# A change to a kernel

A Trainium2 kernel in Tile. Each change is traced through the code before it is run; then its result is given, and at the end why.

## The inputs

From the reference program:

~~~python
D_MODEL = 1024
BATCH = 1
SEQ = 128
DEPTH = 2
DEC_BATCH = 1
DEC_SEQ = 1024
PAST_LEN = 128
GRID_W = 64
HEAD_DIM = 64
N_ATT_HEADS = 4
ATT_WIDTH = N_ATT_HEADS * 2 * HEAD_DIM
N_FOURIER_GROUPS = 4
FOURIER_GROUP_DIM = 64
FOURIER_WIDTH = N_FOURIER_GROUPS * FOURIER_GROUP_DIM
N_GMLP_HEADS = 4
GMLP_HEAD_DIM = 64
GMLP_WIDTH = N_GMLP_HEADS * GMLP_HEAD_DIM
CHUNK = 128
MIX_WIDTH = ATT_WIDTH + FOURIER_WIDTH + GMLP_WIDTH
IN_WIDTH = 4 * ATT_WIDTH + 2 * FOURIER_WIDTH + 3 * GMLP_WIDTH
ROPE_THETA = 10000.0
DEEPNORM_ALPHA = (2.0 * DEPTH) ** 0.25
DEEPNORM_BETA = (8.0 * DEPTH) ** -0.25
LN_EPS = 1e-5
RMS_EPS = 1e-5
BLOCK_Q = 128
kernel_name = 'hybrid_diffattn_fnet_gmlp_flow_step'
_drawn_inputs = setup_inputs
def setup_inputs(seed: int = 0) -> dict:
    key = jax.random.key(seed)
    ks = jax.random.split(key, 20)
    f32 = jnp.float32
    def nrm(k, shape, s):
        return jax.random.normal(k, shape, f32) * s
    return {
        'x_prompt': nrm(ks[0], (BATCH, SEQ, D_MODEL), 1.0),
        'x_sample': nrm(ks[1], (DEC_BATCH, DEC_SEQ, D_MODEL), 1.0),
        'c': nrm(ks[2], (DEC_BATCH, D_MODEL), 1.0),
        'cache_k': nrm(ks[3], (DEC_BATCH, DEPTH, N_ATT_HEADS, PAST_LEN, 2 * HEAD_DIM), 1.0),
        'cache_v': nrm(ks[4], (DEC_BATCH, DEPTH, N_ATT_HEADS, PAST_LEN, 2 * HEAD_DIM), 1.0),
        'c_ctx': nrm(ks[5], (D_MODEL,), 1.0),
        'w_ada': nrm(ks[6], (DEPTH, D_MODEL, 3 * D_MODEL), D_MODEL ** -0.5),
        'b_ada': nrm(ks[7], (DEPTH, 3 * D_MODEL), 0.02),
        'w_in': nrm(ks[8], (DEPTH, D_MODEL, IN_WIDTH), D_MODEL ** -0.5),
        'w_out': nrm(ks[9], (DEPTH, MIX_WIDTH, D_MODEL), DEEPNORM_BETA * MIX_WIDTH ** -0.5),
        'lam_q1': nrm(ks[10], (DEPTH, HEAD_DIM), 0.1),
        'lam_k1': nrm(ks[11], (DEPTH, HEAD_DIM), 0.1),
        'lam_q2': nrm(ks[12], (DEPTH, HEAD_DIM), 0.1),
        'lam_k2': nrm(ks[13], (DEPTH, HEAD_DIM), 0.1),
        'subln_w': 1.0 + nrm(ks[14], (DEPTH, 2 * HEAD_DIM), 0.02),
        'fourier_w': nrm(ks[15], (DEPTH, N_FOURIER_GROUPS, FOURIER_GROUP_DIM, FOURIER_GROUP_DIM), FOURIER_GROUP_DIM ** -0.5),
        'gmlp_ws': nrm(ks[16], (DEPTH, N_GMLP_HEADS, CHUNK, CHUNK), CHUNK ** -0.5),
        'gmlp_bs': nrm(ks[17], (DEPTH, N_GMLP_HEADS, CHUNK), 0.02),
        'ln_g': 1.0 + nrm(ks[18], (DEPTH, D_MODEL), 0.02),
        'ln_b': nrm(ks[19], (DEPTH, D_MODEL), 0.02),
    }
def setup_inputs(seed=0):
    import zlib
    import numpy as np
    out = dict(_drawn_inputs(seed))
    spreads = {}
    factors = {'cache_k': 6.319,
     'cache_v': 5.984,
     'lam_q1': 8.0,
     'lam_k1': 8.0,
     'lam_q2': 5.034,
     'lam_k2': 4.164,
     'subln_w': 8.0,
     'gmlp_bs': 8.0}
    for name, (base, spread) in spreads.items():
        noise = np.random.default_rng([zlib.crc32(name.encode()), seed]).standard_normal(out[name].shape)
        drawn = base * np.exp(spread * noise) if base else spread * noise
        out[name] = __import__('jax').numpy.asarray(drawn.astype(out[name].dtype))
    for name, factor in factors.items():
        out[name] = (out[name] * factor).astype(out[name].dtype)
    return out
~~~

## The kernel

This version passes the check below. Parts that the changes do not touch are left out, as marked.

~~~python
import math
from contextlib import ExitStack
import numpy as np
import concourse.bass as bass
import concourse.tile as tile
from concourse import mybir
from concourse._compat import with_exitstack
F32 = mybir.dt.float32
F32R = mybir.dt.float32r
AF = mybir.ActivationFunctionType
ALU = mybir.AluOpType
AX = mybir.AxisListType
D = 1024
L = 2
H = 4
SEQ_S = 1024
SEQ_P = 128
NT = 9
TOK = 1152
CH = 384
KT = 8
ALPHA = (2.0 * L) ** 0.25
LN_EPS = 1e-5
# ... lines 24 to 35 stand in the diff
H_POOL = ()
# ... lines 37 to 43 stand in the diff
X_BUFS = {"wr": 2, "z": 3, "Q": 2, "sq": 3, "X": 2}
X_TAGS = {n: t for t, names in X_TAGS.items() for n in names}
def f(ap):
    return ap.bitcast(F32)
@with_exitstack
def backbone_step(ctx, tc, xs, xp, cT, w_ada, b_ada, w_in, w_out, ckT, cv, lamv, wf, wsT, bsT,
                  ln_g, ln_b, cst, rope, dft, y_s, y_p, new_k, new_v):
    nc = tc.nc
    pe, dve, act, pool, sp = nc.tensor, nc.vector, nc.scalar, nc.gpsimd, nc.sync
    cp = ctx.enter_context(tc.tile_pool(name="cp", bufs=1))
    hp = ctx.enter_context(tc.tile_pool(name="hp", bufs=1))
    wp = ctx.enter_context(tc.tile_pool(name="wp", bufs=3))
    bp = ctx.enter_context(tc.tile_pool(name="bp", bufs=1))
# ... lines 57 to 66 stand in the diff
        tag = X_TAGS.get(name, "X")
        return wp.tile(list(shape), dt, name=name, tag=tag, bufs=X_BUFS[tag])
    def tB(tag, shape, name, dt=F32R):
        return bp.tile(list(shape), dt, name=name, tag=tag, bufs=2)
    def tR(shape=(128, TOK), name="r", dt=F32):
        return bp.tile(list(shape), dt, name=name, tag="R", bufs=3)
    def tP(shape=(128, TOK), name="p", dt=F32):
        return bp.tile(list(shape), dt, name=name, tag="P", bufs=3)
    def tA(shape=(128, 2, NT, 256), name="a", dt=F32R):
        return bp.tile(list(shape), dt, name=name, tag="A", bufs=1)
    def small(shape, name, bufs=3, dt=F32):
        return st.tile(list(shape), dt, name=name, tag=name, bufs=bufs)
    cs = cp.tile([128, 256], F32, name="cs")
    sp.dma_start(cs, cst[:, 0:256])
    ident, onesm = cs[:, 0:128], cs[:, 128:256]
    rp = cp.tile([128, 2, SEQ_S], F32, name="rp")
    epsr = cp.tile([128, 1], F32, name="epsr")
    halfn = cp.tile([128, 1], F32, name="halfn")
    dve.memset(epsr, RMS_EPS)
    dve.memset(halfn, -0.5)
    sel2 = cp.tile([128, 2, 2], F32, name="sel2")
    dve.memset(sel2, 0.0)
    for c in range(2):
        dve.memset(sel2[:, c, c:c + 1], 1.0)
    csil = cp.tile([128, KT, 2], F32, name="csil")
    cb = tX([128, 34], "cb")
    modT = [cp.tile([128, 2, KT, 2], F32, name=f"modT{l}") for l in range(L)]
    gate_d = dr.tile([L, 2, D], F32, name="gate_d")
    x1_d = [dr.tile([128, D], F32, name=f"x1_{t}") for t in range(NT)]
    mix_d = [dr.tile([128, NT, 6, 128], F32, name=f"mix_{l}") for l in range(L)]
    neglam = cp.tile([128, L], F32, name="neglam")
    subs = cp.tile([128, L], F32, name="subs")
    qps = [cp.tile([128, 2, 128], F32, name=f"qp{i}") for i in range(2)]
    for t in qps:
        pool.memset(t, 0.0)
    def silu_c():
        sp.dma_start(cb, cT)
        c_in = cb[:, 0:16]
        e = tX([128, KT * 2], "gt")
        t = act.activation(e, c_in, AF.Tanh, scale=0.5)
        with tc.issue_after(t.ins):
            act.preload_act_table_set("natural_log_exp_and_others")
        dve.tensor_scalar(e, e, 0.5, 0.5, op0=ALU.mult, op1=ALU.add)
        c2 = csil.rearrange("p k c -> p (k c)")
        dve.tensor_tensor(c2, c_in, e, op=ALU.mult)
    def small_consts():
        lt = tB("K", [128, 512], "lamt", F32)
        sp.dma_start(lt, lamv.partition_broadcast(128))
# ... lines 115 to 117 left out
        dve.tensor_reduce(s, pr.rearrange("p (a d) -> p a d", a=4), axis=AX.X, op=ALU.add)
        act.activation(s, s, AF.Exp)
        for l in range(L):
            dve.scalar_tensor_tensor(neglam[:, l:l + 1], s[:, L + l:L + l + 1], -LAM_INIT[l], s[:, l:l + 1],
                                     op0=ALU.add, op1=ALU.subtract)
            dve.tensor_scalar(subs[:, l:l + 1], cb[:, 32 + l:33 + l], -0.5 * (1.0 - LAM_INIT[l]), None, op0=ALU.mult)
    def mods_bias(l, part):
# ... lines 125 to 133 stand in the diff
        pt = psM((128, KT, 2), "modt")
        for kt in range(KT):
            pe.transpose(pt[:, kt, :], ba[:, kt * 128:(kt + 1) * 128], ident[0:2, 0:2])
        if part == 1:
            dve.tensor_scalar(modT[l][:, 1], pt, 1.0, None, op0=ALU.add)
        else:
            dve.tensor_copy(modT[l][:, 0], pt)
    def mods(l, part):
        acc = [tX([128, D], "macc") for _ in range(2)]
        for kt in range(KT):
            w = tX([128, D], "wada")
            sp.dma_start(w, w_ada[l, kt * 128:(kt + 1) * 128, part * D:(part + 1) * D])
            for c in range(2):
                k = csil[:, kt, c:c + 1]
                if kt == 0:
                    dve.tensor_scalar(acc[c], w, k, None, op0=ALU.mult)
                elif c == 1 and kt in MODS_POOL:
                    act.activation(w, w, AF.Copy, scale=k)
                    pool.tensor_tensor(acc[c], acc[c], w, op=ALU.add)
                else:
# ... lines 154 to 164 stand in the diff
        for i in range(parts):
            dve.bn_stats(bs[:, i], src[:, i * D // parts:(i + 1) * D // parts])
        mv = small([128, 2], "mv")
        dve.bn_aggr(mv, bs)
        rs = small([128, 2], "rs")
        dve.tensor_scalar(rs[:, 0:1], mv[:, 1:2], LN_EPS, None, op0=ALU.add)
        pool.tensor_tensor(rs[:, 1:2], rs[:, 0:1], halfn, op=ALU.pow)
        return mv[:, 0:1], rs[:, 1:2]
    def normalize(dst, src, on_act=False):
        mu, rstd = norm_stats(src)
        if on_act:
            nb = small([128, 1], "nb")
# ... lines 177 to 181 left out
    def load_x0(t):
        if t in (5, 6, 8):
            if t == 6:
                x68.append(tB("K", (128, 2, D), "x0", F32))
            xn = tX((128, D), "x0") if t == 5 else x68[0][:, t // 8]
        else:
            xn = (tR if t % 2 else tP)((128, D), "x0")
        sp.dma_start(xn, xp if t == 8 else xs[t * 128:(t + 1) * 128])
        return xn
    Hc = {}
    def new_h(c):
        Hc[c] = hp.tile([128, 2, KT, CH], F32R, name=f"H{c}", tag=f"H{c}", bufs=1)
# ... lines 194 to 203 stand in the diff
            for j in range(4):
                kt = half * 4 + j
                sc, sh = modT[l][:, 1, kt, cnd:cnd + 1], modT[l][:, 0, kt, cnd:cnd + 1]
                if half == 0 or l:
                    act.activation(h32[:, j], pt[:, j], AF.Identity, bias=sh, scale=sc)
                else:
                    dve.tensor_scalar(h32[:, j], pt[:, j], sc, sh, op0=ALU.mult, op1=ALU.add)
# ... lines 211 to 222 stand in the diff
            for i, xn in enumerate(xs3):
                pe.transpose(pt[:, i * 128:(i + 1) * 128], xn[:, kt * 128:(kt + 1) * 128], ident)
            for cnd, sl in ((0, slice(0, 256 if c == 2 else CH)), (1, slice(256, CH))):
                if cnd == 0 or c == 2:
                    sc, sh = modT[l][:, 1, kt, cnd:cnd + 1], modT[l][:, 0, kt, cnd:cnd + 1]
                    if j and c >= AFF:
                        dve.tensor_scalar(h32[:, j, sl], pt[:, sl], sc, sh, op0=ALU.mult, op1=ALU.add)
                    else:
                        act.activation(h32[:, j, sl], pt[:, sl], AF.Identity, bias=sh, scale=sc)
        ks = slice(2 * kp, 2 * kp + 2)
        hi, lo = Hc[c][:, 0, ks], Hc[c][:, 1, ks]
        act.activation(hi, h32, AF.Copy)
        (pool if c * 4 + kp in H_POOL else dve).tensor_tensor(lo, h32, f(hi), op=ALU.subtract)
    def start(proj):
        raw = [hp.tile([128, 3, KT, 256], F32, name="wa", tag=f"H{c}", bufs=1) for c in (1, 2)]
        raw.append(tA((128, 2, KT, 256), "wa", F32))
# ... lines 239 to 245 stand in the diff
        sel8 = big[:, 4 * CH + KT * 32:]
        dve.memset(c32, 0.0)
        dve.tensor_copy(c32[:, :, 0:2], csil)
        dve.tensor_reduce(sel8, ident.rearrange("p (j q) -> p q j", j=4)[:, 0:2], axis=AX.X, op=ALU.add)
        def project(q):
            for kt in (2 * q, 2 * q + 1):
                for i in range(3):
                    for n, (a, b) in enumerate(((0, 0), (0, 1), (1, 0))):
                        pe.matmul(z[:, i, :CH], lhsT=proj.w[i][:, a, kt, :], rhs=Hc[0][:, b, kt, :],
                                  start=kt == 0 and n == 0, stop=kt == KT - 1 and n == 2)
        for q in range(4):
            cols = slice(q * 256, q * 256 + 256)
            for part in (1, 0):
# ... lines 259 to 269 left out
                acc = psM((128, 256), "macc")
                for e in range(2):
                    for j in range(4):
                        kt = 4 * e + j
                        pe.matmul(acc[32 * j:32 * j + 32], lhsT=c32[:, kt], rhs=w[:, kt], start=e == 0, stop=e == 1,
                                  skip_group_check=True)
                sb = tX([128, 256], "modacc")
                act.activation(sb, acc, AF.Copy)
                pt = psM((128, 2, 2), "modt")
                for j in range(2):
                    pe.matmul(pt[:, j], lhsT=sb[:, j * 128:(j + 1) * 128], rhs=sel8, start=True, stop=True)
# ... lines 281 to 287 stand in the diff
        project(3)
        sp.dma_start(rp, rope)
        for c in (1, 2):
            new_h(c)
        late = []
# ... lines 293 to 299 stand in the diff
            if g:
                g()
        for _ in proj.gen(range(0, 3), together=True, chunks=(1,)):
            pass
# ... lines 304 to 310 stand in the diff
        act.activation(hi, raw, AF.Copy)
        eng.tensor_tensor(lo, raw, f(hi), op=ALU.subtract)
    def load_w128(l, u, name="wraw"):
        w = tW([128, 2, KT, 128], "w128")
# ... lines 315 to 321 left out
    def mm_dims(w, c, late=None):
        z = psM((128, CH), "z")
        n = 0
        for kt in range(KT):
# ... lines 326 to 337 stand in the diff
        for i, t in enumerate(ts):
            c, o = t // 3, (t % 3) * 128
            n = 0
            for kt in range(KT):
# ... lines 342 to 345 left out
                yield 218
            for kt in range(KT):
                pe.matmul(z[:, i, :], lhsT=Hc[c][:, 0, kt, o:o + 128],
                          rhs=w[1][:, kt, :], start=False, stop=kt == KT - 1)
                if kt % 2:
                    yield 218
        return z
    def silu_to(dst, z, tmp):
        act.activation(tmp, z, AF.Exp, scale=-1.0)
        act.activation(tmp, tmp, AF.Ln, bias=1.0)
        act.activation(tmp, tmp, AF.Exp, scale=-1.0)
        dve.tensor_tensor(dst, z, tmp, op=ALU.mult)
    def rotate(z, c, scale, dst, prompt):
        n = CH if c < 2 else 256
        zz = tX([128, CH], "zz")
        sh = tX([128, CH], "sh")
        act.activation(zz, z, AF.Copy, scale=scale)
        if c == 2:
            for dst_p, r in prompt:
                act.activation(dst_p, zz[r, 256:384], AF.Copy)
        sl = slice(c * CH, c * CH + n)
        dve.stream_shuffle(sh[:, :n], zz[:, :n], mask=SWAP)
        pool.tensor_tensor(sh[:, :n], sh[:, :n], rp[:, 1, sl], op=ALU.mult)
        pool.tensor_tensor(zz[:, :n], zz[:, :n], rp[:, 0, sl], op=ALU.mult)
        dst = zz[:, :n] if dst is None else dst[:, sl]
        dve.tensor_tensor(dst, zz[:, :n], sh[:, :n], op=ALU.add)
        return dst
    def split_k(K, sl, src):
        for m, a, b in ((0, 0, 64), (1, 64, 0)):
            act.activation(K[a:a + 64, m, sl], src[a:a + 64], AF.Copy)
            pool.tensor_tensor(K[b:b + 64, m, sl], src[a:a + 64], f(K[a:a + 64, m, sl]), op=ALU.subtract)
    res = {}
    class KUnit:
        def __init__(self, l, h):
            self.u = (l, U_K + h)
            self.l, self.h = l, h
        def begin(self):
            K = self.K = tB("K", [128, 2, TOK], "K")
            kp = self.kp = small([128, 128], "kp", 2)
            kc = tX([128, 128], "kc")
            sp.dma_start(kc, ckT[self.l, self.h])
            split_k(K, slice(SEQ_S, TOK), kc)
            res["k", self.l, self.h] = K, kp
        def chunk(self, c, z):
            r = rotate(z, c, 1.0, None, [(self.kp, slice(0, 128))])
            split_k(self.K, slice(c * CH, c * CH + r.shape[1]), r)
            if c == 2:
                sp.dma_start(new_k[self.l, self.h], self.kp)
    class QUnit:
        def __init__(self, l, h):
            self.u = (l, U_Q + h)
            self.key = ("q", l, h)
        def begin(self):
            self.r, self.p = tR(name="qr"), qps[self.key[2] % 2]
            res[self.key] = self.r, self.p
        def chunk(self, c, z):
            halves = [slice(64 * m, 64 * m + 64) for m in range(2)]
            rotate(z, c, 0.125, self.r, [(self.p[r, m], r) for m, r in enumerate(halves)])
    class VUnit:
        def __init__(self, l, h):
            self.u = (l, U_V + h)
            self.l, self.h = l, h
        def begin(self):
            V = self.V = tB("V", [128, 2, NT, 128], "V")
            self.vp = small([128, 128], "vp", 2)
            vc = tX([128, 128], "vc")
            sp.dma_start(vc, cv[self.l, self.h])
            act.activation(V[:, 0, 8], vc, AF.Copy)
            pool.tensor_tensor(V[:, 1, 8], vc, f(V[:, 0, 8]), op=ALU.subtract)
            res["v", self.l, self.h] = V, self.vp
        def chunk(self, c, z):
            vT = tX([128, CH], "vT")
            act.activation(vT, z, AF.Copy)
            return lambda: self.turn(c, vT)
        def turn(self, c, vT):
            V = self.V
            pt = psM((128, 3, 128), "vt")
            for j in range(3):
                pe.transpose(pt[:, j], vT[:, j * 128:(j + 1) * 128], ident)
            n = 3 if c < 2 else 2
            sl = slice(3 * c, 3 * c + n)
            act.activation(V[:, 0, sl], pt[:, :n], AF.Copy)
            if c == 2:
                act.activation(self.vp, pt[:, 2], AF.Copy)
                sp.dma_start(new_v[self.l, self.h], self.vp)
            dve.tensor_tensor(V[:, 1, sl], pt[:, :n], f(V[:, 0, sl]), op=ALU.subtract)
    class GUnit:
        def __init__(self, l, u, key):
            self.u = (l, u)
            self.key = key
        def begin(self):
# ... lines 437 to 443 stand in the diff
        def load_to(self, i, name="wraw"):
            while self.loaded <= min(i, len(self.units) - 1):
                self.w[self.loaded] = load_w128(*self.units[self.loaded].u, name)
                self.loaded += 1
        def gen(self, which, together=False, chunks=(0, 1, 2)):
            late = None
            for g in ([which] if together else [[i] for i in which]):
# ... lines 451 to 454 left out
                for c in chunks:
                    for i in g:
                        z = yield from mm_dims(self.w[i], c, late)
                        with tc.high_priority(offset=LATE):
                            late = self.units[i].chunk(c, z)
# ... lines 460 to 467 left out
    class Stream:
        def __init__(self, *gens):
            self.gens, self.debt = list(gens), 0.0
        def fill(self, ns):
            self.debt += ns
            while self.gens and self.debt > 0:
                try:
                    self.debt -= next(self.gens[0])
                except StopIteration:
                    self.gens.pop(0)
            if not self.gens:
                self.debt = 0.0
        def until(self, *units):
            while self.gens and not finished.issuperset(units):
                self.debt = 0.0
                self.fill(1)
        def drain(self):
            self.fill(float("inf"))
            self.debt = 0.0
    def softmax_diff(l, p1, p2, zz, name):
        rz = small([128, 2], "rz")
        dve.reciprocal(rz, zz)
        pool.tensor_scalar(p2, p2, rz[:, 1:2], neglam[:, l:l + 1], op0=ALU.mult, op1=ALU.mult)
        return dve.scalar_tensor_tensor(p1, p1, rz[:, 0:1], p2, op0=ALU.mult, op1=ALU.add)
    def square_o(o, n):
# ... lines 493 to 501 stand in the diff
        act.activation(sq[:, :n], sq[:, :n], AF.Exp, scale=-0.5)
        pool.tensor_tensor(m, m, sq[:, :n], op=ALU.mult)
        pool.tensor_tensor(m, m, sq[:, :n], op=ALU.mult)
        pool.tensor_tensor(gs[:, sl], gs[:, sl], sq[:, :n], op=ALU.mult)
        dve.scalar_tensor_tensor(gs[:, sl], m, 3.0, gs[:, sl], op0=ALU.subtract, op1=ALU.mult)
    class Head:
        def __init__(self, l, h):
            self.l, self.h = l, h
            (self.K, self.kp), (self.qr, self.qp) = (res.pop((n, l, h)) for n in "kq")
        def begin_values(self):
            (self.V, self.vp), self.gs = (res.pop((n, self.l, self.h)) for n in "vg")
        def pack(self, p):
            qr, qs = self.qr, slice(p * 256, p * 256 + 256)
            Q = self.Q = tX([128, 3, 256], "Q", F32R)
            act.activation(Q[0:64, 0], qr[0:64, qs], AF.Copy)
            act.activation(Q[64:128, 0], qr[0:64, qs], AF.Copy)
            act.activation(Q[64:128, 1], qr[64:128, qs], AF.Copy)
            act.activation(Q[0:64, 1], qr[64:128, qs], AF.Copy)
            for m in range(2):
# ... lines 521 to 599 stand in the diff
                    hd = Head(l, h)
                    Qn = hd.pack(0)
                if i % 2 == 0:
# ... lines 603 to 646 stand in the diff
        w = load_w256(l, U_U)
        for ts in TG:
            z = yield from mm_tok(w, ts)
            act.activation(ug[:, ts[0]:ts[-1] + 1], z, AF.Copy)
        w = load_w256(l, U_GM)
        for ts in TG:
            z = yield from mm_tok(w, ts)
# ... lines 654 to 656 left out
            sl = ug[:, ts[0]:ts[-1] + 1]
            pool.tensor_tensor(sl, sl, g, op=ALU.mult)
    def local_vm(l):
        vm = res["vm", l] = tB("K", [128, NT, 256], "vm", F32)
        w = load_w256(l, U_VM)
        for ts in TG:
# ... lines 663 to 675 left out
            for i in range(n):
                sl = v[:, i // H, (i % H) * 64:(i % H) * 64 + 64]
# ... lines 678 to 691 left out
    def local_gmlp(l):
        ug, vm = (res.pop((n, l)) for n in ("u", "vm"))
        bs = small([128, H], "bs", 1)
        sp.dma_start(bs, bsT[l])
        vr = tA((128, 2, NT, 256), "vr")
        for j in range(2):
            cj = slice(j * 128, (j + 1) * 128)
            ws = tX([128, 2, 128], "ws")
            sp.dma_start(ws, wsT[l, :, 2 * j:2 * j + 2])
            wsr = tX([128, 2, 2, 128], "wsr", F32R)
            split(wsr[:, 0], wsr[:, 1], ws)
            split(vr[:, 0, :, cj], vr[:, 1, :, cj], vm[:, :, cj], dve if j else pool)
            mg = tP((128, NT, 128), "mg")
            for hh in range(2):
# ... lines 706 to 712 stand in the diff
                                             ug[:, t0:t1, ch], op0=ALU.add, op1=ALU.mult)
                    yield 400
            mt = tP((128, NT, 128), "mt")
            pt = psS((128, 3, 4, 128), "mtt")
            for t in range(NT):
                pe.transpose(pt[:, t // 3, t % 3], mg[:, t], ident)
            act.activation(mt.rearrange("p (a t) k -> p a t k", a=3), pt[:, :, 0:3], AF.Copy)
            sp.dma_start(mix_d[l][:, :, 4 + j, :], mt)
            yield 1000
    def split(hi, lo, src, eng=None):
        act.activation(hi, src, AF.Copy)
        (eng or pool).tensor_tensor(lo, src, f(hi), op=ALU.subtract)
    def fourier_weights(l, j):
        wt = tX([128, 64], "wft")
# ... lines 727 to 733 stand in the diff
            pe.matmul(pw[:, q], lhsT=bds[:, q], rhs=wt, start=True, stop=True)
        for g in range(2):
            r = slice(64 * g, 64 * g + 64)
            dve.tensor_copy(bd[r, :, 64 * g:64 * g + 64], pw[r])
# ... lines 738 to 740 left out
    def fourier_tables(l, eo, tab):
        for hf in range(2):
            raw = tX((128, 2, 512), "tabr")
            sp.dma_start(raw, dft[eo, hf].rearrange("p (a n) -> p a n", a=2))
            sl = slice(2 * hf, 2 * hf + 2)
            split(tab[0][:, sl], tab[1][:, sl], raw, dve if hf else pool)
    PASSES = ((0, 0), (0, 1), (1, 0))
    def fourier_prepare(l):
# ... lines 749 to 765 left out
        ta = tA((128, 2, 4, 512), "taba")
        tab[0] = ta[:, 0], ta[:, 1]
        fourier_tables(l, 0, tab[0])
        res["four", l] = fo, bdr, tab, fp
        yield 0
    def local_fourier(l):
        gsf = [res.pop(("gf", l, j)) for j in range(2)]
        fo, bdr, tab, fp = res.pop(("four", l))
        dftp = tX((128, 256), "dftp")
        sp.dma_start(dftp, cst[:, 512:768])
        for j in range(2):
            cj = slice(j * 128, (j + 1) * 128)
# ... lines 778 to 784 stand in the diff
            dve.tensor_tensor(pq[:, 1], sp_, f(pq[:, 0]), op=ALU.subtract)
            yield 500
            e512 = small([128, 2, 2], "e512", 2, F32R)
            for eo in (1, 0):
                s = psM((128, 2, 256), "dft")
# ... lines 790 to 823 left out
    def load_w_out(l):
# ... lines 825 to 830 left out
        for kt, tg in ((0, "V"), (1, "K"), (7, "V")):
            t = tB(tg, [128, 2, D], "wob")
            load(kt, t[:, 0], t[:, 1])
        h2 = hp.tile([128, 6, D], F32R, name="wo2", tag="H2", bufs=1)
        for i, kt in enumerate((2, 3, 6)):
            load(kt, h2[:, 2 * i], h2[:, 2 * i + 1])
        ta = tA((128, 4, D), "woa")
        for i, kt in enumerate((4, 5)):
# ... lines 839 to 847 left out
    def out_proj(l, wo, mx):
# ... lines 849 to 855 left out
        for t in (0, 1, 2, 3, 4, 5, 8, 6, 7):
# ... lines 857 to 866 left out
            for n in range(nc_):
                z = psM((128, w), "y")
                ns = slice(n * w, (n + 1) * w)
# ... lines 870 to 898 left out
    def projection(l):
        units = []
        for h in range(H):
            units += [KUnit(l, h), VUnit(l, h), QUnit(l, h), GUnit(l, U_G + h, ("g", l, h))]
# ... lines 903 to 906 left out
    for l in range(L):
        if l:
            proj = projection(l)
        fill = Stream(proj.gen(range(0, 3), together=True, chunks=(0, 1, 2) if l else (2,)), proj.gen(range(3, 4 * H)),
                      local_vm(l), local_u(l), local_f(l))
# ... lines 912 to 921 stand in the diff
        fill.gens.append(Units([GUnit(l, U_GF + j, ("gf", l, j)) for j in range(2)]).gen(range(2)))
        fill.fill(1000)
        while fill.gens:
            post.fill(700)
            fill.fill(1500)
        post.drain()
        Hc.clear()
        Stream(local_fourier(l)).drain()
        out_proj(l, load_w_out(l), load_mix(l, 0, first=True))
def _constants():
# ... lines 932 to 946 left out
    for p in range(128):
        ax, half, fr = (p % 64) // 32, (p % 32) // 16, p % 16
# ... lines 949 to 1000 left out
~~~

## The check

Each version is built for the chip and then run in the instruction-level simulator with its race detector on. The run must end, and the outputs must be finite and agree with the reference within bounds. A version can fail by a data race, a semaphore race, a deadlock, NaN or inf, wrong values, a read of memory that it has not written, or a refusal by the build. The simulator fills memory that was never written with NaN and refuses most reads of bytes that still belong to an earlier tile. Tile gives a tile its slot at its first write; tiles of one tag take their slots in the order in which the code first writes them, while other ready work may be reordered; a deadlock over slots is found when the kernel is built.

## Change 1, to the kernel above

~~~diff
--- before.py
+++ after.py
@@ -24,12 +24,11 @@
 RMS_EPS = 1e-5
 LAM_INIT = [0.8 - 0.6 * math.exp(-0.3 * l) for l in range(L)]
 SWAP = [k ^ 16 for k in range(32)]
-PACE = 2
-SHARE = [2, 1.3, 1.7, 0.7, 1.3]
+GAPS = {True: (2600, 1300, 1300, 1900, 200), False: (2600, 1300, 1300, 1000, 0)}
 EARLY, LATE = 200, 0
 MODS_POOL = (1, 4, 7)
 MHEAD = 2
-MFILL = 630
+MFILL = 0.42
 TAIL = 4
 START_X = (1, 2, 0, 0, 0, 0, 0, 6)
 START_W = (0, 0, 1, 2, 0, 0, 0, 0)
@@ -37,7 +36,7 @@
 AFF = 3
 NACT = ()
 NEARLY = 6
-FILL = [1600, 1500, 1500, 2950]
+SCALE = [1.0, 1.0, 1.0, 1.55]
 U_Q, U_K, U_V, U_G, U_F, U_GF, U_U, U_VM, U_GM = 0, 4, 8, 12, 16, 18, 20, 22, 24
 X_TAGS = {"wr": ("wraw", "woraw", "wada", "tabr", "mr", "ba"), "z": ("zz", "sh", "gt", "vT", "gmt", "gmg", "fot", "vs", "bd", "pqp", "ws", "kc", "vc", "modacc"), "Q": ("Q", "bdr", "wsr", "h32"),
           "sq": ("sq", "wft", "dftp", "msq", "bds", "cb", "Pp")}
@@ -57,10 +56,10 @@
     st = ctx.enter_context(tc.tile_pool(name="st", bufs=4))
     ps = ctx.enter_context(tc.tile_pool(name="ps", bufs=1, space=bass.MemoryType.PSUM))
     dr = ctx.enter_context(tc.tile_pool(name="dr", bufs=1, space=bass.MemoryType.DRAM))
-    def psS(shape=(128, 3, 512), name="S"):
-        return ps.tile(list(shape), F32, name=name, tag="S", bufs=2)
+    def psS(shape=(128, 5 * 512), name="S"):
+        return ps.tile(list(shape), F32, name=name, tag="S", bufs=1)
     def psM(shape=(128, 512), name="mm"):
-        return ps.tile(list(shape), F32, name=name, tag="mm", bufs=2)
+        return ps.tile(list(shape), F32, name=name, tag="mm", bufs=3)
     def tW(shape, name="w", dt=F32R):
         return wp.tile(list(shape), dt, name=name, tag="W", bufs=3)
     def tX(shape, name="x", dt=F32):
@@ -125,9 +124,7 @@
         ba = tX([2, D], "ba")
         sp.dma_start(ba, b_ada[l, part * D:(part + 1) * D].partition_broadcast(2))
         return ba
-    def mods_finish(l, part, acc, ba):
-        for n in range(2):
-            dve.tensor_tensor(ba[:, n * 512:(n + 1) * 512], acc[n], ba[:, n * 512:(n + 1) * 512], op=ALU.add)
+    def mods_finish(l, part, ba):
         if part == 2:
             sp.dma_start(gate_d[l], ba)
             return
@@ -154,11 +151,14 @@
                     dve.scalar_tensor_tensor(acc[c], w, k, acc[c], op0=ALU.mult, op1=ALU.add)
             yield 1000
         ba = mods_bias(l, part)
-        mres = psS((2, 2, 512), "mres")
         for n in range(2):
+            ns = slice(n * 512, (n + 1) * 512)
+            mres = psM((2, 512), "mres")
             for c in range(2):
-                pe.matmul(mres[:, n], lhsT=sel2[:, c], rhs=acc[c][:, n * 512:(n + 1) * 512], start=c == 0, stop=c == 1)
-        mods_finish(l, part, [mres[:, n] for n in range(2)], ba)
+                pe.matmul(mres, lhsT=sel2[:, c], rhs=acc[c][:, ns], start=c == 0, stop=c == 1)
+            dve.tensor_tensor(ba[:, ns], mres, ba[:, ns], op=ALU.add)
+            yield 1000
+        mods_finish(l, part, ba)
         yield 1000
     def norm_stats(src, parts=2):
         bs = small([128, 4, 6], "bns", 2)[:, :parts]
@@ -194,10 +194,11 @@
     def make_h(l, t, xn):
         cnd = 1 if t == 8 else 0
         c, o = t // 3, (t % 3) * 128
+        both = psS((128, 2, 4, 128), "xt")
         for half in range(2):
             ks = slice(half * 4, half * 4 + 4)
             h32 = tX([128, 4, 128], "h32")
-            pt = psS((128, 4, 128), "xt")
+            pt = both[:, half]
             for j in range(4):
                 kt = half * 4 + j
                 pe.transpose(pt[:, j, :], xn[:, kt * 128:(kt + 1) * 128], ident)
@@ -211,12 +212,9 @@
             hi, lo = Hc[c][:, 0, ks, o:o + 128], Hc[c][:, 1, ks, o:o + 128]
             act.activation(hi, h32, AF.Copy)
             pool.tensor_tensor(lo, h32, f(hi), op=ALU.subtract)
-    def make_h_pair(l, c, kp, xs3, h32):
-        if c == 1 and kp % 2 == 0:
+    def make_h_pair(l, c, kp, xs3, h32, pts):
+        if c and kp % 2 == 0:
             pts = [psM((128, CH), "xt") for _ in range(2)]
-        else:
-            pt = psS((128, 2, 512), "xt")
-            pts = [pt[:, 0, :CH], pt[:, 1, :CH]]
         for j in range(2):
             kt = 2 * kp + j
             pt = pts[j]
@@ -239,7 +237,8 @@
         raw = [r[:, i] for r in raw for i in range(r.shape[1])]
         xn = []
         new_h(0)
-        z = psS(name="z")
+        z = psS((128, 5, 512), "z")
+        pts = [z[:, 3, :CH], z[:, 4, :CH]]
         big = tB("V", (128, 4 * CH + KT * 32 + 2), "h32", F32)
         h2 = big[:, 0:4 * CH].rearrange("p (a b c) -> p a b c", a=2, b=2)
         c32 = big[:, 4 * CH:4 * CH + KT * 32].rearrange("p (k c) -> p k c", k=KT)
@@ -281,7 +280,7 @@
                 bias = cb[:, 16 + part * KT + 2 * q:18 + part * KT + 2 * q].unsqueeze(2).to_broadcast([128, 2, 2])
                 dve.scalar_tensor_tensor(modT[0][:, part, 2 * q:2 * q + 2], pt, float(part), bias,
                                          op0=ALU.add, op1=ALU.add)
-            make_h_pair(0, 0, q, xn[:3], h2[:, q % 2])
+            make_h_pair(0, 0, q, xn[:3], h2[:, q % 2], pts)
             if q:
                 project(q - 1)
                 proj.units[q - 1].begin()
@@ -293,7 +292,7 @@
         for i in range(NEARLY, 6):
             normalize(xn[i], xn[i], on_act=i + 1 in NACT)
         for kp in range(4):
-            make_h_pair(0, 1, kp, xn[3:6], h2[:, kp % 2])
+            make_h_pair(0, 1, kp, xn[3:6], h2[:, kp % 2], pts)
             if kp < 3:
                 late.append(proj.units[kp].chunk(0, z[:, kp, :CH]))
         for g in late:
@@ -304,7 +303,7 @@
         for i in range(max(NEARLY, 6), 9):
             normalize(xn[i], xn[i], on_act=i + 1 in NACT)
         for kp in range(4):
-            make_h_pair(0, 2, kp, xn[6:9], h2[:, kp % 2])
+            make_h_pair(0, 2, kp, xn[6:9], h2[:, kp % 2], pts)
     def load_unit(l, u, hi, lo, eng=pool, name="wraw"):
         raw = tX([128, KT, 128], name)
         sp.dma_start(raw, w_in[l, u].rearrange("p (k m) -> p k m", k=KT))
@@ -326,12 +325,9 @@
             for a, b in ((0, 0), (0, 1), (1, 0)):
                 pe.matmul(z, lhsT=w[:, a, kt, :], rhs=Hc[c][:, b, kt, :], start=n == 0, stop=n == 23)
                 n += 1
-            if kt >= 3 and late and not held:
+            if kt == 3 and late:
                 late()
-                late = None
             yield 486
-        if late:
-            late()
         return z
     def mm_tok(w, ts):
         z = psM((128, len(ts), 256), "zt")
@@ -437,7 +433,7 @@
             self.gs = res[self.key] = tR(name="gs")
         def chunk(self, c, z):
             silu_to(self.gs[:, c * CH:(c + 1) * CH], z, tX([128, CH], "gt"))
-    finished, held = set(), set()
+    finished = set()
     class Units:
         def __init__(self, units):
             self.units, self.w, self.loaded = units, {}, 0
@@ -493,9 +489,11 @@
         sq = tX([128, 256], "sq")
         act.activation(sq[:, :n], o, AF.Square)
         return sq
-    def finish_o(l, o, ms, sq, n, gs, sl):
-        pe.matmul(ms, lhsT=onesm, rhs=sq[:, :n], start=True, stop=True)
+    def begin_o(l, o, n, gs, sl):
+        sq = square_o(o, n)
         dve.scalar_tensor_tensor(gs[:, sl], o, subs[:, l:l + 1], gs[:, sl], op0=ALU.mult, op1=ALU.mult)
+        return sq
+    def finish_o(ms, sq, n, gs, sl):
         m = tX([128, 256], "msq")[:, :n]
         act.activation(m, ms, AF.Identity, bias=epsr)
         act.activation(sq[:, :n], m, AF.Ln)
@@ -521,79 +519,90 @@
                 r = slice(64 * m, 64 * m + 64)
                 pool.tensor_tensor(Q[r, 2], qr[r, qs], f(Q[r, m]), op=ALU.subtract)
             return Q
-        def scores(self, Q, i, zz):
-            S, K = [psS() for _ in range(2)], self.K
+        def scores(self, Q, i, zz, aside):
+            S, K = psS(), self.K
             ql = slice((i % 2) * 128, (i % 2) * 128 + 128)
+            parts = [[(0, 512), (512, 1024), (1024, 1152)], [(0, 384), (384, 896), (896, 1152)]]
             for m in range(2):
-                for n in range(3):
-                    pe.matmul(S[m][:, n, :CH], lhsT=Q[:, m, ql], rhs=K[:, m, n * CH:(n + 1) * CH], start=True, stop=False)
-            for n in range(3):
-                for m in range(2):
-                    r = slice(64 * m, 64 * m + 64)
-                    pe.matmul(S[m][:, n, :CH], lhsT=Q[r, 2, ql], rhs=K[r, m, n * CH:(n + 1) * CH],
-                              start=False, stop=True)
+                for k0, k1 in parts[m]:
+                    pe.matmul(S[:, m * TOK + k0:m * TOK + k1], lhsT=Q[:, m, ql], rhs=K[:, m, k0:k1],
+                              start=True, stop=False, skip_group_check=True)
+            for m, n in ((0, 2), (1, 1), (0, 0), (1, 2), (0, 1), (1, 0)):
+                r = slice(64 * m, 64 * m + 64)
+                k0, k1 = parts[m][n]
+                pe.matmul(S[:, m * TOK + k0:m * TOK + k1], lhsT=Q[r, 2, ql], rhs=K[r, m, k0:k1],
+                          start=False, stop=True, skip_group_check=True)
+            after = aside(S[:, 2 * TOK:]) if aside else None
             ps = []
             for m in range(2):
                 nm = small([128, 1], "nm", 4)
-                dve.tensor_reduce(nm, S[m][:, :, :CH], axis=AX.XY, op=ALU.max, negate=True)
+                Sm = S[:, m * TOK:(m + 1) * TOK]
+                dve.tensor_reduce(nm, Sm, axis=AX.X, op=ALU.max, negate=True)
                 P = tP(name="P")
-                act.activation(P.rearrange("p (c k) -> p c k", c=3), S[m][:, :, :CH], AF.Exp, bias=nm,
-                               accum_out=zz[:, m:m + 1])
+                act.activation(P, Sm, AF.Exp, bias=nm, accum_out=zz[:, m:m + 1])
                 ps.append(P)
+            if after:
+                after()
             return ps
-        def transpose(self, i, a):
-            if i % 2 == 0:
+        def transpose(self, i, a, c):
+            if i % 2 == 0 and c == 0:
                 self.A = tA()
-            T = psS((128, 3, 4, 128), "T")
+            T = psM((128, 3, 128), "T")
             ql = slice((i % 2) * 128, (i % 2) * 128 + 128)
-            for kt in range(NT):
-                pe.transpose(T[:, kt // 3, kt % 3, :], a[:, kt * 128:(kt + 1) * 128], ident)
-            hi = self.A[:, 0, :, ql].rearrange("p (c k) q -> p c k q", c=3)
-            lo = self.A[:, 1, :, ql].rearrange("p (c k) q -> p c k q", c=3)
-            act.activation(hi, T[:, :, 0:3], AF.Copy)
-            dve.tensor_tensor(lo, T[:, :, 0:3], f(hi), op=ALU.subtract)
+            for kt in range(3):
+                pe.transpose(T[:, kt, :], a[:, (3 * c + kt) * 128:(3 * c + kt + 1) * 128], ident)
+            hi, lo = (self.A[:, e, 3 * c:3 * c + 3, ql] for e in range(2))
+            act.activation(hi, T, AF.Copy)
+            dve.tensor_tensor(lo, T, f(hi), op=ALU.subtract)
         def values(self, p):
-            pv = psS((128, 2, 256), "pv")
+            pv = psM((128, 2, 256), "pv")
             for kt in range(NT):
                 for e, (a, b) in enumerate(((0, 0), (0, 1), (1, 0))):
                     pe.matmul(pv[:, 0, :], lhsT=self.V[:, a, kt, :], rhs=self.A[:, b, kt, :],
                               start=kt == 0 and e == 0, stop=kt == 8 and e == 2)
-            sq = square_o(pv[:, 0], 256)
-            return lambda: finish_o(self.l, pv[:, 0], pv[:, 1], sq, 256, self.gs, slice(p * 256, (p + 1) * 256))
+            sl = slice(p * 256, (p + 1) * 256)
+            sq = begin_o(self.l, pv[:, 0], 256, self.gs, sl)
+            def finish():
+                pe.matmul(pv[:, 1], lhsT=onesm, rhs=sq[:, :256], start=True, stop=True)
+                finish_o(pv[:, 1], sq, 256, self.gs, sl)
+            return finish
         def store(self):
             sp.dma_start(mix_d[self.l][:, :, self.h, :], self.gs.rearrange("p (t k) -> p t k", t=NT))
         def prompt(self):
-            l = self.l
-            nm = small([128, 2], "nmp", 2)
-            zz = small([128, 2], "zzp", 2)
             P = tX([128, 2, 128], "Pp")
-            for m in range(2):
-                S = psM((128, 128), "sp")
-                pe.matmul(S, lhsT=self.qp[:, m], rhs=self.kp, start=True, stop=True)
-                dve.tensor_reduce(nm[:, m:m + 1], S, axis=AX.X, op=ALU.max, negate=True)
-                act.activation(P[:, m], S, AF.Exp, bias=nm[:, m:m + 1], accum_out=zz[:, m:m + 1])
-                yield 0.5 * PACE
-            softmax_diff(l, P[:, 0], P[:, 1], zz, "p")
-            yield 0.5 * PACE
-            pt = psM((128, 128), "atp")
-            pe.transpose(pt, P[:, 0], ident)
-            aT = P[:, 1]
-            act.activation(aT, pt, AF.Copy)
-            yield 0.5 * PACE
-            pv = psM((128, 2, 128), "pvp")
-            held.add(1)
-            pe.matmul(pv[:, 0], lhsT=self.vp, rhs=aT, start=True, stop=True)
-            sq = square_o(pv[:, 0], 128)
-            yield 0.5 * PACE
-            finish_o(l, pv[:, 0], pv[:, 1], sq, 128, self.gs, slice(SEQ_S, TOK))
-            held.clear()
+            sl = slice(SEQ_S, TOK)
+            def scores(free):
+                S = free.rearrange("p (m k) -> p m k", m=2)
+                for m in range(2):
+                    pe.matmul(S[:, m], lhsT=self.qp[:, m], rhs=self.kp, start=True, stop=True)
+                def after():
+                    nm = small([128, 2], "nmp", 2)
+                    zz = small([128, 2], "zzp", 2)
+                    dve.tensor_reduce(nm, S, axis=AX.X, op=ALU.max, negate=True)
+                    for m in range(2):
+                        act.activation(P[:, m], S[:, m], AF.Exp, bias=nm[:, m:m + 1], accum_out=zz[:, m:m + 1])
+                    softmax_diff(self.l, P[:, 0], P[:, 1], zz, "p")
+                return after
+            def turn(free):
+                pe.transpose(free[:, 0:128], P[:, 0], ident)
+                return lambda: act.activation(P[:, 1], free[:, 0:128], AF.Copy)
+            def product(free):
+                pe.matmul(free[:, 0:128], lhsT=self.vp, rhs=P[:, 1], start=True, stop=True)
+                def after():
+                    self.sq = begin_o(self.l, free[:, 0:128], 128, self.gs, sl)
+                return after
+            def norm(free):
+                pe.matmul(free[:, 0:128], lhsT=onesm, rhs=self.sq[:, :128], start=True, stop=True)
+                return lambda: finish_o(free[:, 0:128], self.sq, 128, self.gs, sl)
+            return [scores, turn, product, norm]
     def attention(l, fill):
         hd = Qn = None
         turn = None
-        done = None
-        side = Stream()
-        for n in range(8 * H + 2):
+        finish = None
+        side = []
+        for n in range(8 * H + 1):
             h, i = min(n // 8, H - 1), n % 8
+            gaps = GAPS[i % 2 == 0]
             if n < 8 * H:
                 if i == 0:
                     fill.until((l, U_K + h), (l, U_Q + h), (l, U_V + h))
@@ -603,44 +612,38 @@
                     Q = Qn
                 zz = small([128, 2], "zz2", 4)
                 with tc.high_priority(offset=EARLY):
-                    p1, p2 = hd.scores(Q, i, zz)
+                    p1, p2 = hd.scores(Q, i, zz, side.pop(0) if side else None)
                 if i % 2 == 0 and i < 6:
                     Qn = hd.pack(i // 2 + 1)
+            if finish:
                 with tc.high_priority(offset=EARLY):
-                    side.fill(1)
-                yield h, 2 if done else 0
-            if done:
-                if done[1] == 0:
-                    fill.until((l, U_G + done[0].h))
-                    done[0].begin_values()
-                with tc.high_priority(offset=EARLY):
-                    finish = done[0].values(done[1])
-                with tc.high_priority(offset=EARLY):
-                    side.fill(1)
-                yield h, 3
-                with tc.high_priority(offset=EARLY):
-                    finish()
-                if done[1] == 0:
-                    side.gens.append(done[0].prompt())
-                if done[1] == 3:
-                    with tc.high_priority(offset=EARLY):
-                        side.drain()
-                    done[0].store()
-                done = None
+                    finish[0]()
+                if finish[1]:
+                    finish[1].store()
+                finish = None
+            if n < 8 * H:
+                yield h, gaps[0]
             if turn:
                 th, ti, ta = turn
-                with tc.high_priority(offset=EARLY):
-                    th.transpose(ti, ta)
+                for c in range(3):
+                    with tc.high_priority(offset=EARLY):
+                        th.transpose(ti, ta, c)
+                    yield h, gaps[1 + c]
                 if ti % 2 == 1:
-                    done = th, ti // 2
+                    if ti == 1:
+                        fill.until((l, U_G + th.h))
+                        th.begin_values()
+                        side += th.prompt()
+                    with tc.high_priority(offset=EARLY):
+                        finish = th.values(ti // 2), th if ti == 7 else None
+                    yield h, gaps[4]
                 turn = None
-                with tc.high_priority(offset=EARLY):
-                    side.fill(1)
-                yield h, 1 if i % 2 == 0 else 4
             if n < 8 * H:
                 with tc.high_priority(offset=EARLY):
                     softmax_diff(l, p1, p2, zz, "s")
                 turn = hd, i, p1
+        finish[0]()
+        finish[1].store()
     TG = [[0, 1], [2, 3], [4, 5], [6, 7], [8]]
     def local_u(l):
         ug = res["u", l] = tB("V", [128, NT, 256], "ug", F32)
@@ -706,7 +709,7 @@
                 h = 2 * j + hh
                 ch = slice(h * 64, (h + 1) * 64)
                 for t0, t1 in ((0, 5), (5, 9)):
-                    s = psS((128, t1 - t0, 64), "sg")
+                    s = psM((128, t1 - t0, 64), "sg")
                     for n, (a, b) in enumerate(((0, 0), (0, 1), (1, 0))):
                         pe.matmul(s, lhsT=wsr[:, a, hh, :], rhs=vr[:, b, t0:t1, ch], start=n == 0, stop=n == 2)
                     dve.scalar_tensor_tensor(mg[:, t0:t1, hh * 64:(hh + 1) * 64], s, bs[:, h:h + 1],
@@ -727,7 +730,7 @@
         sp.dma_start(wt, wf[l, j])
         bd = tX([128, 2, 128], "bd")
         pool.memset(bd, 0.0)
-        pw = psS((128, 2, 64), "pw")
+        pw = psM((128, 2, 64), "pw")
         bds = tX([128, 2, 128], "bds")
         sp.dma_start(bds, cst[:, 256:512].rearrange("p (q k) -> p q k", q=2))
         for q in range(2):
@@ -778,7 +781,7 @@
             w, bd = fo[j], bdr[j]
             PQ = tW((128, 2, 2, 2, 256), "PQ")
             F = res["F", l, j] = tR(name="F")
-            sp_ = psS((128, 256), "dftp")
+            sp_ = psM((128, 256), "dftp")
             pe.matmul(sp_, lhsT=fp[j], rhs=dftp, start=True, stop=True)
             pq = tX((128, 2, 256), "pqp", F32R)
             act.activation(pq[:, 0], sp_, AF.Copy)
@@ -912,10 +915,10 @@
         extra = [mods(l, 2)] + ([mods(l + 1, 0), mods(l + 1, 1)] if l + 1 < L else [])
         extra = Stream(*extra)
         with tc.manual_schedule(engines={mybir.EngineType.PE}):
-            for n, (h, step) in enumerate(attention(l, fill)):
-                fill.fill(FILL[h] * SHARE[step])
+            for h, ns in attention(l, fill):
+                fill.fill(ns * SCALE[h])
                 if h >= MHEAD:
-                    extra.fill(MFILL)
+                    extra.fill(ns * MFILL)
         extra.drain()
         fill.drain()
         post = Stream(local_gmlp(l), fourier_prepare(l))
~~~

### Trace

1. Hunks in order.
- Constants: `GAPS`, `SCALE`, `MFILL` change pacing only.
- `psS`: tag `S`, 5×512 fp32, `bufs=1` (5 banks). `psM`: tag `mm`, `bufs=3` (3 banks).
- `mods_finish`/`mods`: the add moves into `mods`, one `psM((2, 512))` per half.
- `make_h`: one `psS((128, 2, 4, 128))`, one bank per half.
- `make_h_pair`/`start`: `pts` is `z[:, 3]`, `z[:, 4]`, or two `psM` tiles when `c and kp % 2 == 0`.
- `mm_dims`: `held` goes; `late()` runs at `kt == 3`.
- `begin_o`/`finish_o`: the `gs` scaling moves earlier, the `onesm` matmul moves to the callers.
- `scores`: one S tile, both maps at offsets 0 and 1152, `aside` uses columns 2304 to 2560.
- `transpose`, `values`: `psM` tiles; the transpose runs in three parts.
- `prompt`: four stages in the tail of S.
- `attention`: new order of stages.
- `sg`, `pw`, `dftp`: tag `S` to tag `mm`.
- Main loop: fills scaled by `ns`.

2. PSUM space. 5 + 3 = 8 banks, previously 6 + 2. New `psM` shapes: `T` 384, `pv` 512, `sg` 5×64 = 320, `pw` 128, `dftp` 256, `mres` 512 fp32, each within a bank. `mtt` stays on `S` with 3 banks. It fits.

3. Banks in `scores`. Map 0 covers columns 0-512 (bank 0), 512-1024 (bank 1), 1024-1152 (bank 2). Map 1 adds 1152: 1152-1536 (bank 2), 1536-2048 (bank 3), 2048-2304 (bank 4). No output crosses a bank; the widest is 512. The aside takes 2304-2560, also bank 4.

4. Written-bits. The first loop issues six matmuls with `start=True`, full 128 partitions. The third writes columns 1024-1152 in bank 2. The fourth, map 1 part 0, writes 1152-1536 in the same bank, again with `start=True`. The Trainium skill, "PSUM — Partial Sum Buffer", states that a first matmul clears the bits of the whole 2 KiB bank on the quadrants it writes, and that a later matmul without the flag overwrites where the bit is clear. So after the fourth matmul the bits of columns 1024-1152 are clear. Does anything set them again before the second pass? The fifth and sixth go to banks 3 and 4. The second loop starts with `(0, 2)`: `pe.matmul(S[:, 1024:1152], lhsT=Q[r, 2, ql], rhs=K[r, 0, 1024:1152], start=False)`. It finds clear bits and overwrites. `skip_group_check=True` is set on both loops, so the group check does not stop them.

5. What is lost. `Q[r, 2]` is `qr - f(Q[r, m])`, the small remainder of the float32r split. Columns 1024-1152 of map 0 then hold only remainder × K, close to zero, in place of q·k. `KUnit.begin` fills those keys with `split_k(K, slice(SEQ_S, TOK), kc)`: the cached keys, which the inputs scale by 6.319. With `scale=0.125` and 64 dims, ordinary scores have spread near 1, cached ones near 6, so the cached keys dominate the true softmax. Map 0 instead gives them weight near exp(0). This happens for every `i` from 0 to 7, every head and both layers. The values stay finite: the maximum is finite, the row sum is at least 1, and every column of 0-2304 was written. The result is a large finite error in `y_s`. The other five parts keep their bits: banks 0, 1, 3, 4 see one start each, and part (1, 0) is the last starter in bank 2.

6. Row tiles in the second loop. `r` is 0:64 for map 0 and 64:128 for map 1, two row tiles. The same skill page warns that different row tiles must not write one bank at once. The bank sequence is 2, 3, 0, 4, 1, 2, with row tiles alternating. Neighbours never share a bank. Bank 2 is written first by rows 0:64 and last by rows 64:128, with four matmuls between and no semaphore in the printed lines. Between the first and the last lie `(1, 1)` and `(1, 2)` on rows 64:128, which the last follows on its own tile, so real overlap is unlikely. The first-pass matmuls span all rows. Whether the race detector counts this pair depends on nothing printed; it remains a possible bank conflict.

7. The aside. Its matmul is issued after `(1, 2)` finished bank 4's group, so its `start=True` clears bits that no later accumulate needs. Prompt `scores` writes two single matmuls, each start and stop, into bank 4; data stays. `turn`, `product`, `norm` each write `free[:, 0:128]` before their `after` reads it, under the same S tile. The reduce over `Sm` of map 0 and map 1 share bank 2 across VectorE and ScalarE within one tensor, which Tile serializes by bank.

8. Stage timing. `turn` with `ti == 1` is handled at `i = 2`, where `side` gains four stages; they pop at `i = 3, 4, 5, 6`. For `h = 3` that is n = 27 to 30, below 32. `finish` for `ti == 7` is set at n = 8h + 8 and runs with `store()` at the next trip, after `norm`. For the last head it is set at n = 32 and runs in the two lines after the loop. `gs` is complete when stored. `self.A = tA()` for the next even `ti` comes after `values` has read the old one.

9. Slots of tag `sq` (3 bufs). `P` is first written at `i = 3` and read last at `i = 5`. The `sq` from `values(0)` is released by `finish` at `i = 3`; that of `values(1)` lives from `i = 4` to `i = 5`; `self.sq` from `i = 5` to `i = 6`. At `product`'s `after`, `P` has been read by the matmul, and `values(1)`'s tile is live: at most three. `msq` is then written at `i = 5` in `finish`, with `self.sq` and its own `sq` live; `P`'s slot is free because its last reader, the `product` matmul, precedes. No cycle shows.

10. Slots of tag `mm` (3 bufs). `pv` is held from `values` to `finish` on the next trip, across the `gaps[4]` fill. A half-done `z` of `mm_dims` holds a second; `late()` takes the third for `vt` and its readers are ScalarE and VectorE, which free it without later PE work. Within that gap `mres` or a new `z` waits only on a finished tile. The lines of `gen` and `mm_tok` that fix exact overlap are left out.

11. `start`. `z` with one slot stays live through `c = 2`, writing banks 3 and 4 while `project` accumulates in banks 0 to 2; the transposes clear only their own banks. For odd `kp` the passed `pts` is used, since the rebinding is local. `late` at `kt == 3` always fires, as `kt` runs to 7. In `mods`, `mres` is consumed before the yield, and `ba` is DMA-written first.

12. Weighing. The cleared bits in bank 2 (steps 4, 5) occur on every schedule and the simulator follows those bits. The row-tile pair of step 6 and a slot deadlock are only possible. The forecast is a build and run that finish with finite but wrong attention outputs.

Verdict before the run: it gives wrong values (chance of passing: 6 in 100).

### Result

The version failed with a data race.

~~~text
PsumBankConflict: PSUM bank conflict (core 0): PE WRITE(S_855) and the earlier PE WRITE(S_855) both use PSUM bank 2, partitions 0-31, and nothing orders them: the earlier instruction is PE instruction #387 and engine PE is only synchronized with PE instructions through #350. PSUM collision: two Tensor Engine matmuls from different row tiles (stationary operands at SBUF partitions 0 and 64, tiling mode 64x128) write the same PSUM bank quadrant (partitions 0-127 and 0-127) without ordering. The PE array runs different row tiles of one tiling mode concurrently; on trn2 this is NRT error 1004 (PSUM_COLLISION) at 4 or more fp32 columns per matmul and silently wrong sums at 1-2 columns.
Prior Instruction I-862 :  PE Matmult out=[dt.float32@S_855_set+1024:[[2560, 128], [1, 128]]] in=[dt.float32r@K_284_set+1024:[[2304, 64], [1, 128]], dt.float32r@Q_847_set+512:[[768, 64], [1, 128]]] start_tensor_calc=False stop_tensor_calc=True tile_size=(64, 128) tile_position=(0, 0) 
Current Instruction I-867 :  PE Matmult out=[dt.float32@S_855_set+1152:[[2560, 128], [1, 384]]] in=[dt.float32r@K_284_set+148608:[[2304, 64], [1, 384]], dt.float32r@Q_847_set+49664:[[768, 64], [1, 128]]] start_tensor_calc=False stop_tensor_calc=True tile_size=(64, 128) tile_position=(64, 0)  update:S[PE_49]+=15
~~~

## Trying a fix

Step 6 named this pair: I-862 is part (0, 2) on row tile 0, I-867 is part (1, 0) on row tile 64, both in bank 2 of S_855. Step 4's cleared bits strike the same bank. Repair both: full rows there, and map 0 finished before map 1 starts.

~~~diff
--- before.py
+++ after.py
@@ -524,13 +524,17 @@
             ql = slice((i % 2) * 128, (i % 2) * 128 + 128)
             parts = [[(0, 512), (512, 1024), (1024, 1152)], [(0, 384), (384, 896), (896, 1152)]]
+            def low(m, n, r):
+                k0, k1 = parts[m][n]
+                pe.matmul(S[:, m * TOK + k0:m * TOK + k1], lhsT=Q[r, 2, ql], rhs=K[r, m, k0:k1],
+                          start=False, stop=True, skip_group_check=True)
             for m in range(2):
                 for k0, k1 in parts[m]:
                     pe.matmul(S[:, m * TOK + k0:m * TOK + k1], lhsT=Q[:, m, ql], rhs=K[:, m, k0:k1],
                               start=True, stop=False, skip_group_check=True)
-            for m, n in ((0, 2), (1, 1), (0, 0), (1, 2), (0, 1), (1, 0)):
-                r = slice(64 * m, 64 * m + 64)
-                k0, k1 = parts[m][n]
-                pe.matmul(S[:, m * TOK + k0:m * TOK + k1], lhsT=Q[r, 2, ql], rhs=K[r, m, k0:k1],
-                          start=False, stop=True, skip_group_check=True)
+                if m == 0:
+                    low(0, 2, slice(0, 128))
+            for m, n in ((1, 1), (0, 0), (1, 2), (0, 1)):
+                low(m, n, slice(64 * m, 64 * m + 64))
+            low(1, 0, slice(0, 128))
             after = aside(S[:, 2 * TOK:]) if aside else None
             ps = []
~~~

Bank 2 now sees only full-row matmuls, and map 0's sum there is complete before map 1's start clears bits. Full rows add the other map's remainder times the low half of K, as small as the remainder product already omitted. All rows of Q[:, 2] and K are written. No space is added. Remaining risks: the aside's full-row matmul after a row tile in bank 4, and slot order in the left-out lines. Chance of passing: 77 in 100.

The patched version passed the check.

The build, the race detector and the comparison with the reference passed, though the patched version was not run on a chip. The patch cures both faults in bank 2 at once, so neither part is proven alone: the run reported only the row tiles. It gives up row tiling for two of the six remainder parts and adds a cross term of two small halves.

## Why change 1 failed

The rule comes from the message and the Trainium skill, "PSUM — Partial Sum Buffer": matmuls from different row tiles must not write one bank × quadrant at once, and software must synchronize them. Tile gives these two PE writes to one bank of one tile queue order only. Before the change each map had its own `S[m]` tile, so within one call of `scores` the two row tiles never shared a bank. On a chip an overlap gives error 1004 at these widths; whether it occurs across four matmuls is not run.

The second fault has its own rule on the same page: `start=True` clears the bits of the whole bank on the quadrants written, so a part still to be accumulated there is overwritten. It would give wrong sums on a chip on every schedule. No run reported it, because the conflict stopped the run first.

The trace in hindsight. Step 6 noted "no semaphore in the printed lines", then discounted the pair: "real overlap is unlikely", and "it remains a possible bank conflict". It assumed that distance in issue order protects the bank. Distance in issue order is no synchronization, and the skill page demands synchronization between row tiles. The missing order was therefore certain, as the bank sequence 2, 3, 0, 4, 1, 2 showed.

Step 12 then ranked wrongly: "The row-tile pair of step 6 and a slot deadlock are only possible." The conflict arises inside `scores`, while wrong values are judged only after the run ends. Steps 4 and 5 hold by the skill page, though their effect was never seen in a run; the patched version removes it together with the conflict.

To carry over. When a PSUM repacking puts two outputs in one bank, list the bank and row tile of each partial-height matmul: two row tiles of one tiling mode on one bank × quadrant with nothing that orders them are a conflict even with four matmuls in between. Such a race stops the run before any wrong value is compared.
